# A change to a kernel

A Trainium2 kernel in Tile. Each change is traced through the code before it is run; then its result is given, and at the end why.

## The inputs

From the reference program:

~~~python
D_MODEL = 2048
BATCH = 1
SEQ = 512
DEPTH = 1
HEAD_DIM = 64
MIX_WIDTH = D_MODEL
N_HEADS_A = (MIX_WIDTH // 2) // HEAD_DIM
N_HEADS_B = (MIX_WIDTH // 2) // HEAD_DIM
WIDTH_A = N_HEADS_A * HEAD_DIM
WIDTH_B = N_HEADS_B * HEAD_DIM
IN_WIDTH = 4 * WIDTH_A + 4 * WIDTH_B
DILATED_CONFIGS = ((128, 1), (512, 4), (2048, 16))
NUM_BUCKETS = 32
T5_MAX_DISTANCE = 1024
GRID_W = 64
NA_ROWS = 8
NA_COLS = 16
NA_COL_BLOCKS = GRID_W // NA_COLS
NA_KEY_COLS = 2 * NA_COLS
DEEPNORM_ALPHA = (2.0 * DEPTH) ** 0.25
DEEPNORM_BETA = (8.0 * DEPTH) ** -0.25
LN_EPS = 1e-5
NEG_INF = -1e30
kernel_name = "hybrid_dilated_neighbourhood_encoder"
_drawn_inputs = setup_inputs
def setup_inputs(seed: int = 0) -> dict:
    key = jax.random.key(seed)
    ks = jax.random.split(key, 7)
    x = jax.random.normal(ks[0], (BATCH, SEQ, D_MODEL), jnp.float32)
    col_scale = np.ones((IN_WIDTH,), np.float32)
    col_scale[2 * WIDTH_A:3 * WIDTH_A] = DEEPNORM_BETA
    col_scale[4 * WIDTH_A + 2 * WIDTH_B:4 * WIDTH_A + 3 * WIDTH_B] = DEEPNORM_BETA
    w_in = (jax.random.normal(ks[1], (DEPTH, D_MODEL, IN_WIDTH), jnp.float32)
            * D_MODEL ** -0.5 * jnp.asarray(col_scale))
    w_out = jax.random.normal(ks[2], (DEPTH, MIX_WIDTH, D_MODEL), jnp.float32) * (MIX_WIDTH ** -0.5 * DEEPNORM_BETA)
    t5_bias = jax.random.normal(ks[3], (NUM_BUCKETS, N_HEADS_A), jnp.float32) * 0.5
    na_rpb = jax.random.normal(ks[4], (DEPTH, N_HEADS_B, 2 * NA_ROWS - 1, 2 * NA_COLS - 1), jnp.float32) * 0.5
    ln_gain = 1.0 + 0.05 * jax.random.normal(ks[5], (DEPTH, D_MODEL), jnp.float32)
    ln_bias = 0.02 * jax.random.normal(ks[6], (DEPTH, D_MODEL), jnp.float32)
    return {"x": x, "w_in": w_in, "w_out": w_out, "t5_bias": t5_bias,
            "na_rpb": na_rpb, "ln_gain": ln_gain, "ln_bias": ln_bias}
def setup_inputs(seed=0):
    import zlib
    import numpy as np
    out = dict(_drawn_inputs(seed))
    spreads = {}
    factors = {'t5_bias': 7.82, 'na_rpb': 6.29, 'ln_bias': 2.785}
    for name, (base, spread) in spreads.items():
        noise = np.random.default_rng([zlib.crc32(name.encode()), seed]).standard_normal(out[name].shape)
        drawn = base * np.exp(spread * noise) if base else spread * noise
        out[name] = __import__('jax').numpy.asarray(drawn.astype(out[name].dtype))
    for name, factor in factors.items():
        out[name] = (out[name] * factor).astype(out[name].dtype)
    return out
~~~

## The kernel

This version passes the check below. Parts that the changes do not touch are left out, as marked.

~~~python
import numpy as np
import concourse.bass as bass
import concourse.tile as tile
from concourse import mybir
F32 = mybir.dt.float32
F32R = mybir.dt.float32r
BF16 = mybir.dt.bfloat16
AF = mybir.ActivationFunctionType
ALU = mybir.AluOpType
D = 2048
S = 512
H = 16
KT = D // 128
PAIRS = 8
# ... lines 15 to 20 left out
ROW = 1024
WARM = 6
HALF = 256
# ... lines 24 to 30 left out
def _bucket_rows():
    delta = np.arange(-511, 512)
    n = np.abs(delta)
    mult = (n <= 64) * 1.0 + (n <= 256) * (n % 4 == 0) + (n % 16 == 0)
    rows = np.zeros((33, ROW), np.float32)
    rows[_buckets(delta), np.arange(1023)] = -1.0
# ... lines 37 to 48 left out
def _view(t, offset, dims):
    return bass.AP(tensor=t.tensor, offset=t.offset + offset, ap=dims)
BLOCKS = (("k", 0), ("q", 0), ("v", 0), ("k", 1), ("q", 1), ("v", 1))
ORDER = [(m % 2, m // 2) for m in range(2 * PAIRS)]
EARLY, MID = 4, 4
AWAKE = 9
BIAS = ((0, 24), (192, 32), (448, 24))
BW = 640
def hybrid_layer(tc, xT, xn, w_in, w_early, w_mid, w_gate, w_out, t5x, brow, rpb, cmask, eye, gain, lbias, out):
    nc = tc.nc
    from contextlib import ExitStack
    with ExitStack() as ctx:
        const = ctx.enter_context(tc.tile_pool(name="const", bufs=1))
        arena = ctx.enter_context(tc.tile_pool(name="arena", bufs=1))
        small = ctx.enter_context(tc.tile_pool(name="small", bufs=4))
        dram = ctx.enter_context(tc.tile_pool(name="dram", bufs=1, space=bass.MemoryType.DRAM))
        pacc = ctx.enter_context(tc.tile_pool(name="pacc", bufs=4, space=bass.MemoryType.PSUM))
        pss = ctx.enter_context(tc.tile_pool(name="pss", bufs=2, space=bass.MemoryType.PSUM))
        pst = ctx.enter_context(tc.tile_pool(name="pst", bufs=2, space=bass.MemoryType.PSUM))
        def f(ap):
            return ap.bitcast(F32)
        def split(raw, hi, lo):
            nc.scalar.activation(hi, raw, AF.Copy)
            nc.vector.tensor_tensor(lo, raw, f(hi), ALU.subtract)
        sizes = {"x": 1024, "s": 2048, "c": 1024, "n": 512, "r": 1024, "h": 1024, "t": 1024, "b": 1152, "u": 1024}
        def slot(tag, dtype=F32, name=None):
            return arena.tile([128, sizes[tag[0]]], dtype, name=name or tag, tag=tag)
        class Ring:
            def __init__(self, *tags):
                self.tags, self.n = tags, 0
            def next(self, name, dtype=F32):
                tag = self.tags[self.n % len(self.tags)]
                self.n += 1
                return slot(tag, dtype, name)
        def bank(pool, name):
            tag = {id(pacc): "acc", id(pss): "sc", id(pst): "pt"}[id(pool)]
            return pool.tile([128, 512], F32, name=name, tag=tag)
        halves = Ring(*(f"h{i}" for i in range(6)))
        ring_b = Ring("b0", "b1")
        def load_split(ring, src, width=1024):
            raw = ring.next("wraw")[:, :width]
# ... lines 90 to 95 left out
        idle = bank(pss, "sc")
        for _ in range(WARM):
# ... lines 98 to 106 left out
        y_d = dram.tile([PAIRS, 128, 2, S], F32, name="y_d")
        t_d = dram.tile([4, 4, 128, 1024], F32, name="t_d")
        rc_d = dram.tile([2 * PAIRS, 8, 128], F32, name="rc_d")
        v_d = [dram.tile([PAIRS, 128, 4, 256], F32, name=f"v{g}_d") for g in range(2)]
        def prep_a():
# ... lines 112 to 116 left out
            row = ring_b.next("bias")
            def rows():
# ... lines 119 to 132 left out
        def prep_b(g):
            held = []
            def rows():
# ... lines 136 to 160 left out
        X = [slot(f"x{k}", F32R, f"xk{k}").rearrange("p (s q) -> p s q", s=2) for k in range(KT)]
# ... lines 162 to 166 left out
        def operand(i, k):
            src, off = {1: (X, 0), 7: (X, HALF), 2: (X, 0), 4: (X, HALF), 5: (A5, 0), 6: (A6, 0), 3: (A3, 0)}[i]
# ... lines 169 to 213 left out
        def plain_block(src):
            ring = Ring("r8", "r9", "t4", "t5", "t6", "t7")
            sums = Ring("t0", "t1")
            accs = [bank(pacc, "acc") for _ in range(EARLY)]
            width = 128 * EARLY
            def mms(n, k, w, j, c=slice(0, S)):
                h, l = X[k][:, 0, c], X[k][:, 1, c]
                m = slice(128 * j, 128 * j + 128)
                acc = accs[j][:, c]
# ... lines 223 to 225 left out
            raws, last = [], []
            for i in range(8):
                xr = slot(f"r{i}", F32, "xraw")[:, :1024].rearrange("p (s q) -> p s q", s=2)
                raws.append(xr)
                for s in range(2):
                    k, n = i + 8 * s, 2 * i + s
                    if n == 0:
                        raw = ring.next("wraw")
# ... lines 234 to 284 left out
        def strassen_block(src, kind, g, hooks):
            base = len(jobs)
            units, tiles = (2, 1) if kind == "s" else (4, 2)
            def load(q, tags):
                def run():
                    for u in range(units):
                        raw = slot(tags[u], F32, "braw")
# ... lines 292 to 295 left out
            def product(i, pool, q, other=None, onto=None):
                accs = [] if onto is None else onto
                first, skip = onto is None, onto is not None
                def add(u):
                    if other is not None:
                        nc.vector.tensor_tensor(raws[q][u], raws[q][u], raws[other][u], ALU.add)
                def high(u):
                    h = halves.next("wh", F32R)
                    nc.scalar.activation(h, raws[q][u], AF.Copy)
                    return h
                def low(u, h):
                    l = halves.next("wl", F32R)
                    nc.vector.tensor_tensor(l, raws[q][u], f(h), ALU.subtract)
                    return h, l
                def run(u, h, l):
                    if u == 0 and first:
                        accs.extend(bank(pool, "acc") for _ in range(tiles))
                    if kind == "s":
                        for kk in range(4):
                            k = 4 * u + kk
                            ah, al = operand(i, k)
                            for n in range(2):
                                c = slice(256 * kk + 128 * n, 256 * kk + 128 * n + 128)
                                o = accs[0][:, HALF * n:HALF * n + HALF]
                                nc.tensor.matmul(o, h[:, c], ah, start=first and k == 0 and n == 0, stop=False, skip_group_check=skip)
                                nc.tensor.matmul(o, h[:, c], al, start=False, stop=False, skip_group_check=skip)
                                nc.tensor.matmul(o, l[:, c], ah, start=False, stop=k == 7 and n == 1, skip_group_check=skip)
                    for t in range(2 if kind != "s" else 0):
                        for kk in range(2):
                            k = 2 * u + kk
                            ah, al = operand(i, k)
                            c = slice(512 * kk, 512 * kk + 512)
                            q = slice(128 * t, 128 * t + 128)
                            nc.tensor.matmul(accs[t], ah[:, q], h[:, c], start=first and k == 0, stop=False, skip_group_check=skip)
                            nc.tensor.matmul(accs[t], al[:, q], h[:, c], start=False, stop=False, skip_group_check=skip)
                            nc.tensor.matmul(accs[t], ah[:, q], l[:, c], start=False, stop=k == 7, skip_group_check=skip)
                    if u == units - 1:
                        next(hooks, lambda: None)()
                jobs.extend((lambda u=u: add(u), lambda u=u: high(u), lambda h, u=u: low(u, h),
                             lambda h, l, u=u: run(u, h, l)) for u in range(units))
                return accs
            def at(product_, u, fn):
                behind.setdefault(base + units * product_ + u, []).append(fn)
# ... lines 339 to 346 left out
            p1 = product(1, pss, 0)
            p5 = product(5, pacc, 0, 1)
# ... lines 349 to 363 left out
            def combine_(t):
                r1, u3, w, c22 = (pair(n)[t] for n in ("r1", "u3", "w", "c22"))
# ... lines 366 to 368 left out
            def last(name, t):
                r1, w = pair("r1")[t], pair("w")[t]
# ... lines 371 to 377 left out
            home = {"c22": "c22", "c11": "u3", "c12": "r1", "c21": "w"}
# ... lines 379 to 384 left out
            def put(name, ch, half, t):
                o = p1[t] if name == "c11" else pair(home[name])[t]
                if kind == "v":
                    store_v(g, ch, half, t, o)
                    return
                sg = vst.next("sg")[:, :512]
                silu(sg, o)
                for n in range(2):
                    nc.sync.dma_start(sg_d[EARLY + 2 * ch + n][:, HALF * half:HALF * half + HALF], sg[:, HALF * n:HALF * n + HALF])
# ... lines 394 to 402 left out
        def run_blocks():
            ready = []
            for n in range(-4, len(jobs) + 8):
# ... lines 406 to 414 left out
                if 0 <= n < len(jobs):
                    jobs[n][3](*ready.pop(0))
        def sum_weights(n, u, kk):
            c, two = slice(512 * kk, 512 * kk + 512), []
            def load():
                two.extend(slot(f"b{m}", F32, "wsum")[:, :1024].rearrange("p (s q) -> p s q", s=2) for m in range(2))
                for m, q in enumerate((0, 8, 12, 4)):
                    nc.gpsimd.dma_start(two[m // 2][:, m % 2], w_out[q + u][:, c])
            def put(m):
                a, b = two
                o, p = ((a[:, 0], a[:, 1]), (a[:, 1], b[:, 0]), (b[:, 0], a[:, 0]), (b[:, 1], b[:, 0]))[m]
                nc.vector.tensor_tensor(o, o, p, ALU.add)
                nc.gpsimd.dma_start(t_d[m][u][:, c], o)
            behind.setdefault(n, []).append(load)
            for m in range(4):
                behind.setdefault(n + (5, 7, 8, 9)[m], []).append(lambda m=m: put(m))
        plain_block(w_early)
        tables = [lambda: None] * 4 + prep_b(0) + prep_b(1)
        hooks = {0: [lambda: None, prep_a()] + [lambda h=h: prep_heads(h) for h in range(0, 16, 4)], **dict(zip((1, 2, 3), (tables[:7], tables[7:14], tables[14:])))}
        for i, (kind, g) in enumerate(BLOCKS):
            strassen_block(w_in[16 * i:16 * i + 16], kind, g, iter(hooks.get(i, ())))
            if i == 0:
                for k in range(8):
                    behind.setdefault(4 + k, []).append(lambda k=k: split(late[k // 4][:, k % 4], A3[k][:, 0], A3[k][:, 1]))
            if i == 3:
                strassen_block(w_mid, "s", None, iter(()))
        for n, start in enumerate((93, 103, 113, 123, 133, 143, 153, 163)):
            sum_weights(start, n // 2, n % 2)
        with tc.manual_schedule(engines={mybir.EngineType.PE, mybir.EngineType.DVE, mybir.EngineType.Activation}):
            run_blocks()
        back = slot("s0", F32, "xback").rearrange("p (k q) -> p k q", k=8)
        for k in range(8):
            nc.sync.dma_start(back[:, k], xT[2 * k][:, HALF:])
            split(back[:, k], X[k][:, 0, HALF:], X[k][:, 1, HALF:])
        sg_out, sg_ring, rc_ring, y_ring = Ring("n6"), Ring("n8", "n9"), Ring("n10"), Ring("n5", "n7", "n11")
        stream = [w_gate[i] for i in range(2 * (2 * PAIRS - EARLY - MID))] + [w_out[8 * dc + u] for dc in (2, 3) for u in range(4)]
        left = [0] * len(stream)
        stream += [w_out[u] for u in range(4)]
        raw_ring, raws, ready, lows_due = Ring("r8", "r9", "c0", "c1"), [], [], []
        step, tasks = [-PROLOGUE], {}
        held = []
        def later(k, fn, dve=False):
            tasks.setdefault(step[0] + k, []).append((fn, dve))
        def prepare():
            while lows_due:
                low = lows_due.pop(0)
                low()
                held[:] = [h for h in held if h[1] is not low]
            while stream and len(raws) < 4:
                raws.append(raw_ring.next("wraw"))
                nc.sync.dma_start(raws[-1], stream.pop(0))
            if not left:
                return
            left.pop()
            raw = raws.pop(0)
            h, l = halves.next("wh", F32R), halves.next("wl", F32R)
            ready.append((h, l))
            later(1, lambda: nc.scalar.activation(h, raw, AF.Copy))
            def low():
                if not done:
                    nc.vector.tensor_tensor(l, raw, f(h), ALU.subtract)
                    done.append(True)
            done = []
            lows_due.append(low)
            later(1 if step[0] % 4 else 2, low, 1)
        def next_weight():
            prepare()
            return ready.pop(0)
        s_ring, p_ring = Ring("n0", "n1"), Ring("n2", "n3", "n4")
        orders = "p (h b q) -> p b h q", "p (b h q) -> p b h q"
        def gate_unit(j):
            acc = bank(pacc, "acc")
            for u in range(2):
                wh, wl = next_weight()
                for n, (w, s) in enumerate(((wh, 0), (wh, 1), (wl, 0))):
                    for k in range(8):
                        nc.tensor.matmul(acc, w[:, k * 128:k * 128 + 128], X[8 * u + k][:, s],
# ... lines 492 to 494 left out
            def second():
                nc.vector.scalar_tensor_tensor(sg, sg, 1.0, acc, op0=ALU.add, op1=ALU.mult)
                nc.gpsimd.dma_start(sg_d[j], sg)
            later(0, lambda: nc.scalar.activation(sg, acc, AF.Tanh, scale=0.5))
            later(1, second, 1)
        lows = []
        for i in range(2):
            ql = slot(f"t{4 * i + 3}", F32R, "ql").rearrange("p (a n) -> p a n", a=2)
            nc.gpsimd.memset(f(ql), 0.0)
            lows.append(ql)
        def load_kq(i):
            g, j = ORDER[i]
            t0 = 4 * (i % 2)
            kt = slot(f"t{t0}", F32R, "k").rearrange("p (a n) -> p a n", a=2)
            qt = slot(f"t{t0 + 1}", F32R, "q").rearrange("p (a n) -> p a n", a=2)
            ql = lows[i % 2]
            nc.sync.dma_start(f(kt.rearrange("p a n -> p (a n)")), k_d[g][j].rearrange("c s a q -> (c s) (a q)"))
            for a in range(2):
                nc.sync.dma_start(f(qt[:, a]), _view(q_d[g], (256 * j + 64 * a) * S, [[S, 64], [0, 2], [1, S]]))
            nc.sync.dma_start(f(ql[0:128:2]), q_d[g][j][1].rearrange("(a c) q -> c a q", a=2))
            loaded[i] = qt, ql, kt
        def load_v(i):
            g, j = ORDER[i]
            vv = slot(f"t{4 * (i % 2) + 2}", F32R, "vv").rearrange("p (b e) -> p b e", b=4)
            if g == 0:
                nc.sync.dma_start(f(vv.rearrange("p b e -> p (b e)")), v_d[g][j].rearrange("p b e -> p (b e)"))
            else:
                at = j * 128 * 1024
                for p0, c0, n, col, blk in ((0, 0, 4, 8, 0), (64, 0, 3, 0, 1), (64, 3, 1, 0, 0)):
                    nc.sync.dma_start(f(vv[p0:p0 + 64, c0:c0 + n].rearrange("p b e -> p (b e)")),
                                      _view(v_d[g], at + 1024 * col + 256 * blk,
# ... lines 526 to 530 left out
        def softmax(sc, bias, n, grp, i, col, to=0, p=None):
            s = s_ring.next("s")
            p = p_ring.next("p") if p is None else p
            mn = small.tile([128, 1], F32, name="mn", tag="mn")
            if col == 0:
                dens[i] = small.tile([128, 8], F32, name="den", tag="den")
            den = dens[i][:, col:col + 1]
            flat = (s[:, :n], sc[:, :n])
            if grp == 1:
                flat = (t.rearrange("p (r c) -> p r c", r=8) for t in flat)
            nc.vector.tensor_tensor_reduce(*flat, bias, 1.0, 3e38, ALU.add, ALU.min, mn)
# ... lines 542 to 551 left out
        two, outers = [slot(f"b{i}", F32, "biases") for i in range(2)], []
        for t in two:
            outers.append((t[:, 640:896], t[:, 896:1152]))
            nc.gpsimd.memset(t[:, 640:704], 0.0)
            nc.gpsimd.memset(t[:, 1088:1152], 0.0)
        def load_bias(h):
            g, _, _, hg = head(h)
# ... lines 559 to 562 left out
        def scores(n):
            h, b = divmod(n, 4)
            g, i, a, _ = head(h)
            qt, ql, kt = loaded[i]
            cols = slice(128 * b, 128 * b + 128)
            sc = bank(pss, "sc")
            o, ko = sc, kt[:, a]
            if g:
                rows = "p (r w) -> p r w"
                c0, w = COLS[b]
                o = sc[:, :8 * w].rearrange(rows, r=8)
                ko = ko.rearrange(rows, r=8)[:, :, c0:c0 + w]
            nc.tensor.matmul(o, qt[:, a, cols], ko, start=True, stop=False)
            nc.tensor.matmul(o, ql[:, a, cols], ko, start=False, stop=True)
            if g == 0:
                p, exponent = softmax(sc, biases[h][:, 48 - 16 * b:560 - 16 * b], 512, 0, i, 4 * a + b)
# ... lines 579 to 582 left out
            p, exponent = softmax(sc, biases[h][:, at:at + 8 * w].rearrange(rows, r=8), 8 * w, 1, i, 4 * a + b,
# ... lines 584 to 586 left out
        def turn(n):
            h, b = divmod(n, 4)
            p, nch = probs.pop(n)
            if b == 0:
                turned[h] = slot("s0", F32R, "th"), slot("s1", F32R, "tl")
            pt = bank(pst, "pt").rearrange("p (k q) -> p k q", k=4)
# ... lines 593 to 598 left out
            nc.scalar.activation(th, pt[:, :nch], AF.Copy)
# ... lines 600 to 602 left out
        def values(h):
            g, i, a, _ = head(h)
            vv = vs[i]
            pv = bank(pss, "pv")
            parts = near if g else full
            for m, src in enumerate(turned.pop(h)):
                for n, (kc, q0, q1, at) in enumerate(parts):
                    o, w = pv[:, q0:q1], src[:, at:at + q1 - q0]
                    if g and kc == 3:
                        o = pv.rearrange("p (b q) -> p b q", b=4)[:, 0::3]
                        w = src[:, 0:1024].rearrange("p (s q) -> p s q", s=8)[:, 0::7]
                    nc.tensor.matmul(o, vv[:, kc, a], w, start=m == 0 and n == 0, stop=m == 1 and n == 3)
            if a == 0:
                yt[i] = y_ring.next("y")
            me, other = slice(64 * a, 64 * a + 64), slice(64 - 64 * a, 128 - 64 * a)
            return pv[me], pv[other], yt[i][me], tmp[me]
# ... lines 619 to 628 stand in the diff
                rc = rc_ring.next("rc")
# ... lines 630 to 636 stand in the diff
        def gated(i):
            y = yt[i].rearrange("p (h q) -> p h q", h=2)
            def divide():
                nc.vector.tensor_tensor(yt[i], yt[i], rcs[i], ALU.mult)
                divided.add(i)
                later(0, high)
            def high():
                t = slot(y_tags[i], F32R, "yk").rearrange("p (h s q) -> p h s q", h=2, s=2)
                yk.append(t)
                nc.scalar.activation(t[:, :, 0], y, AF.Copy, scale=0.5)
                nc.gpsimd.dma_start(y_d[i % PAIRS][:, i // PAIRS], yt[i])
                hold(2, lambda: low(t))
            def low(t):
                nc.vector.scalar_tensor_tensor(t[:, :, 1], y, 0.5, f(t[:, :, 0]), op0=ALU.mult, op1=ALU.subtract)
                split_y.add(i)
            hold(2, divide)
        y_tags = [f"r{i}" for i in range(8)] + [f"x{i}" for i in range(6)] + ["x14", "x15"]
        yk, z, split_y, divided = [], [], set(), set()
        st = [small.tile([128, 4 + i // 3, 6], F32, name=f"st{i}", tag=f"st{i}", bufs=1) for i in range(4)]
        def out_mms(acc, t, u, wh, wl, first, last, part=slice(0, 512)):
            c = slice(t % 2 * 128, t % 2 * 128 + 128)
            for kk in range(2):
                k = 2 * u + kk
                assert k in split_y
                wk = slice(kk * 512 + part.start, kk * 512 + part.stop)
                for n, (s, w) in enumerate(((0, wh), (1, wh), (0, wl))):
                    nc.tensor.matmul(acc[:, part], yk[k][:, t // 2, s, c], w[:, wk], start=first and kk == 0 and n == 0,
                                     stop=last and kk == 1 and n == 2)
                    yield
        xl = {}
        def put(dc, t, acc, op=ALU.add):
            nc.vector.scalar_tensor_tensor(z[t][dc], xl[t, dc], ALPHA, acc, op0=ALU.mult, op1=op)
        def load_x(t):
            two = slot(f"x{7 + 2 * t}", F32, "xl").rearrange("p (d q) -> p d q", d=2)
            xl[t, 2], xl[t, 3] = two[:, 0], two[:, 1]
            nc.sync.dma_start(two.rearrange("p d q -> p (d q)"), xn[128 * t:128 * t + 128, 1024:2048])
        def out_first(dc):
            if dc == 2:
                for t in range(4):
                    two = slot(f"x{6 + 2 * t}", F32, f"z{t}").rearrange("p (s q) -> p s q", s=2)
                    z.append([None, None, two[:, 0], two[:, 1]])
            accs = []
            for u in range(4):
                wh, wl = next_weight()
                for t in range(4):
                    if u == 0:
                        accs.append(bank(pacc, "acc"))
                    yield from out_mms(accs[t], t, u, wh, wl, u == 0, u == 3)
                    if u == 3 and dc == 2:
                        later(0, lambda t=t: put(dc, t, accs[t]))
                    elif u == 3:
                        at(1 + t, lambda t=t: put(dc, t, accs[t]))
# ... lines 689 to 693 left out
        tmp, row = (lambda t: (t[:, :512], t[0:8, 512:640]))(slot("u0", F32, "tmp"))
        filler = fillers()
        def fill(n):
            for _ in range(n):
                next(filler, None)
        def hold(rank, fn):
            held.insert(sum(r <= rank for r, _ in held), (rank, fn))
        def behind_min(n):
            for _ in range(min(n, len(held))):
                held.pop(0)[1]()
        def close():
            for fn, dve in tasks.pop(step[0], ()):
                if dve and 0 <= step[0]:
                    hold(dve, fn)
                else:
                    fn()
            step[0] += 1
# ... lines 711 to 718 stand in the diff
            W[m] = slot(f"t{m % 4}", F32, "lraw") if m % 8 > 3 else raw_ring.next("lraw")
            nc.sync.dma_start(W[m], late_tiles[m])
        def factor(i, k):
            if i in (1, 2, 4):
                k += 8 if i != 1 else 0
                assert k in split_y
                o = yk[k][:, 1 if i == 4 else 0]
            else:
                assert (i, k) in cut_y
                o = {7: yk[k][:, 1], 5: c1[k]}.get(i)
                if i in (3, 6):
                    o = c23[k][:, :, slice(0, HALF) if i == 6 else slice(HALF, S)]
            return o[:, 0], o[:, 1]
        def convert(m):
            def high():
                h = halves.next("wh", F32R)
                nc.scalar.activation(h, W[m], AF.Copy)
                return h
            def low(h):
                l = halves.next("wl", F32R)
                nc.vector.tensor_tensor(l, W[m], f(h), ALU.subtract)
                return h, l
            if m + 8 < len(late_tiles):
                at(len(jobs) - 1, lambda: fetch(m + 8))
            return high, low
        def product(i, pool, m0, upon=None):
            accs = [] if upon is None else upon
            first, skip = upon is None, upon is not None
            def run(w, u):
                if u == 0 and first:
                    accs.extend(bank(pool, "acc") for _ in range(2))
                for t in range(2):
                    for kk in range(2):
                        k = 2 * u + kk
                        ah, al = factor(i, k)
                        c = slice(512 * kk, 512 * kk + 512)
                        m = slice(128 * t, 128 * t + 128)
                        for n, (a, b) in enumerate(((ah, w[0]), (al, w[0]), (ah, w[1]))):
                            nc.tensor.matmul(accs[t], a[:, m], b[:, c], start=first and k == 0 and n == 0, stop=n == 2 and k == 7,
                                             skip_group_check=skip)
            for u in range(4):
                jobs.append((*convert(m0 + u), lambda w, u=u: run(w, u)))
            return accs
        def second_half(dc, m0):
            accs, now = [], []
            def run(w, u, ts):
                for t in ts:
                    if u == 4:
                        accs.append(bank(pacc, "acc"))
                    for _ in out_mms(accs[t], t, u, *w, u == 4, u == 7):
                        pass
            def first(w, u):
                now[:] = [w]
                run(w, u, (0, 1))
            for u in range(4, 8):
                jobs.append((*convert(m0 + u - 4), lambda w, u=u: first(w, u)))
                jobs.append((None, None, lambda w, u=u: run(now[0], u, (2, 3))))
            return accs
        def project(n):
            if n + 2 < len(jobs) and jobs[n + 2][0]:
                h = jobs[n + 2][0]()
# ... lines 780 to 786 stand in the diff
                fn()
            if n + 2 < len(jobs):
                ready_w.append(jobs[n + 2][1](h) if jobs[n + 2][0] else None)
            if n >= 0:
                jobs[n][2](ready_w.pop(0))
                close()
        yr, xr = Ring("b0", "b1"), Ring("n8", "n9", "n10", "n11")
        c01r, c23r = Ring("n8", "n9"), Ring("n10", "n11")
# ... lines 795 to 801 stand in the diff
            nc.vector.tensor_tensor(a, y4[:, 0:2], y4[:, 1::2], ALU.subtract)
            nc.vector.tensor_tensor(b[:, 0], a[:, 1], y4[:, 0], ALU.subtract)
            nc.vector.tensor_tensor(b[:, 1], y4[:, 2], b[:, 0], ALU.add)
            c1.append(slot(c1_tags[i], F32R, "c1").rearrange("p (s q) -> p s q", s=2))
            if i < 4 and i % 2 == 0:
                t = slot(f"s{i // 2}", F32R, "c23").rearrange("p (n s q) -> p n s q", n=2, s=2)
                c23.extend((t[:, 0], t[:, 1]))
            elif i >= 4:
                c23.append(slot(f"x{2 * i - 1}", F32R, "c23").rearrange("p (s q) -> p s q", s=2))
            cut_y[i] = [(a[:, 0], yk[i][:, 1]), (a[:, 1], c1[i]), (b.rearrange("p n q -> p (n q)"), c23[i])]
        def high_y(i):
            for src, to in cut_y[i]:
                nc.scalar.activation(to[:, 0], src, AF.Copy, scale=0.5)
        def low_y(i):
            for src, to in cut_y[i]:
                nc.vector.scalar_tensor_tensor(to[:, 1], src, 0.5, f(to[:, 0]), op0=ALU.mult, op1=ALU.subtract)
            cut_y.update(((p, i), True) for p in (7, 5, 6, 3))
        def late_x(dc, t):
            xl[t, dc] = xr.next("xl")
            nc.sync.dma_start(xl[t, dc], xn[128 * t:128 * t + 128, 512 * dc:512 * dc + 512])
        def home(tag, dc, *ts):
            two = slot(tag, F32, "z").rearrange("p (s q) -> p s q", s=2)
            for m, t in enumerate(ts):
                z[t][dc] = two[:, m]
        def onto(dc, t, acc):
            nc.vector.tensor_tensor(z[t][dc], acc, z[t][dc], ALU.add)
        def stats(dc, t):
            nc.vector.bn_stats(st[t][:, dc], z[t][dc])
        def done(dc, t, acc):
            onto(dc, t, acc)
            stats(dc, t)
        gb, bb, wts, parts = [], [], {}, {}
        def copy(name, tag, t, acc):
            if name not in parts:
                two = slot(tag, F32, "part")[:, :1024].rearrange("p (s q) -> p s q", s=2)
                parts[name] = [two[:, 0], two[:, 1]]
            nc.scalar.activation(parts[name][t], acc[t], AF.Copy)
        def gains():
            for tiles, src, first, some in ((gb, gain, 0, range(4)), (bb, lbias, 1, (3,))):
                for i in some:
                    t = slot(f"n{first + i}", F32, "gain")
                    nc.sync.dma_start(t, _view(src, 512 * i, [[0, 128], [1, 512]]))
# ... lines 844 to 850 stand in the diff
                for _ in out_mms(acc, t, u, *wts[u], u == 4, u == 7):
                    pass
            accs3[t] = acc
        def finish(dc, t, acc, part=slice(0, 512), n=None):
            nc.vector.tensor_tensor(z[t][dc][:, part], acc[:, part], z[t][dc][:, part], ALU.add)
            nc.vector.bn_stats(st[t][:, dc if n is None else n], z[t][dc][:, part])
        def norm(t):
            mv = small.tile([128, 2], F32, name="mv", tag="mv")
            rs = small.tile([128, 1], F32, name="rs", tag="rs")
            nm = small.tile([128, 1], F32, name="nm", tag="nm")
            def centre(i):
                zt = z[t][i]
                nc.vector.scalar_tensor_tensor(zt, zt, mv[:, 0:1], gb[i], op0=ALU.subtract, op1=ALU.mult)
# ... lines 864 to 874 stand in the diff
            nc.vector.reciprocal(rs, rs)
            rescale(1)
# ... lines 877 to 896 stand in the diff
            at(n, lambda i=i: combine_y(i))
            at(n + 1, lambda i=i: high_y(i))
            at(n + 2, lambda i=i: low_y(i))
        at(16, lambda: home("t4", 0, 0, 1))
        at(22, lambda: home("t6", 1, 0, 1))
        at(29, lambda: home("t5", 1, 2, 3))
# ... lines 903 to 910 stand in the diff
            at(24, lambda t=t: late_x(1, t + 2))
            at(26, lambda t=t: late_x(0, t + 2))
# ... lines 913 to 924 stand in the diff
        engines = {mybir.EngineType.PE, mybir.EngineType.SP, mybir.EngineType.DVE, mybir.EngineType.Activation, mybir.EngineType.Pool}
        with tc.manual_schedule(engines=engines):
            prepare()
            for _ in range(3):
                close()
            while step[0] < 0:
                fill(7)
                close()
            for n in range(132):
                b, i = n % 4, n // 8
                mixing = n % 4 == 2 and 6 <= n <= 130
                amount = ((4, 5, 3, 5) if n < 80 else (4, 4, 3, 4))[b]
                if b == 0 and n < 124:
                    load_bias(n // 4 + 1)
# ... lines 939 to 945 left out
                if mixing:
# ... lines 947 to 951 left out
                    nc.scalar.activation(t, theirs, AF.Copy)
                    nc.vector.tensor_tensor(y, mine, t, ALU.add)
# ... lines 954 to 964 left out
                if n >= 8 and n % 8 == 0:
                    later(0, lambda i=i: nc.vector.reciprocal(dens[i - 1], dens[i - 1]))
                if n >= 8 and n % 8 == 2:
                    share(i - 1)
                if n >= 8 and n % 8 == 4:
                    later(0, lambda i=i: gate(i - 1), 4)
                if n % 8 == 1 and 2 <= i < 2 * PAIRS:
                    gated(i - 2)
                if n % 8 == 7 and i >= 2 * PAIRS - 1:
                    gated(i - 1)
                if n >= 80 and n % 4 == 0 and n < 96:
                    load_x((n - 80) // 4)
                if n == 125:
                    while stream:
                        raws.append(raw_ring.next("wraw"))
                        nc.sync.dma_start(raws[-1], stream.pop(0))
# ... lines 981 to 1004 stand in the diff
            rs = small.tile([128, 1], F32, name="rs", tag="rs")
# ... lines 1006 to 1015 stand in the diff
                queue = queues.pop(0)
                queues.append(queue)
                queue.dma_start(out[384:512, 512 * i + part.start:512 * i + part.stop], zt)
            whole = slice(0, 512)
            nc.vector.reciprocal(rs, rs)
            nc.vector.scalar_tensor_tensor(nm, mv[:, 0:1], -1.0, rs, op0=ALU.mult, op1=ALU.mult)
            nc.vector.tensor_copy(nms[:, 0:2], nm.to_broadcast([128, 2]))
            nc.vector.tensor_tensor(nms[:, 2:3], nm, f(nms[:, 0:1]), ALU.subtract)
            flat = bank(pst, "pt")[0:8, 0:128]
            nc.tensor.transpose(flat, f(nms), ident)
            shifts = []
            left = slot("h0", F32R, "lnleft")[0:8, 0:128]
            nc.scalar.activation(left, flat, AF.Copy)
            for i in (2, 0, 1):
                c = bank(pacc, "acc")
                nc.tensor.matmul(c, left[0:5], rows[i][0:5], start=True, stop=True)
                shifts.append(c)
            centre(3)
            rescale(3, whole, bb[0])
            rescale(2, whole, shifts[0])
# ... lines 1036 to 1065 stand in the diff
def _weights(w_in, w_out):
    w = w_in.reshape(KT, 128, 8192)
    def wide(m, c):
        a = m[:, :, c:c + 512].reshape(8, 2, 128, 512)
        return a.transpose(0, 2, 1, 3).reshape(8, 128, 1024)
    def narrow(c):
        a = w[:, :, c:c + 128].reshape(2, 8, 128, 128)
        return a.transpose(0, 2, 1, 3).reshape(2, 128, 1024)
    order = [i + 8 * s for i in range(8) for s in range(2)]
    gate = [4096 * g + 3072 + 128 * j for g, j in ORDER]
    early = np.concatenate([w[order][:, :, c:c + 128] for c in gate[:EARLY]], axis=2)
    blocks = []
    for kind, g in BLOCKS:
        c = 4096 * g + 1024 * "qkv".index(kind)
        half = [w[8 * i:8 * i + 8, :, c + 512 * j:c + 512 * j + 512].reshape(4, 2, 128, 512) for i in range(2) for j in range(2)]
        blocks.append(np.concatenate(half).transpose(0, 2, 1, 3).reshape(16, 128, 1024))
    wo = w_out.reshape(KT, 128, D)[[8 * g + j for g, j in ORDER]]
    mid = []
    for i in range(2):
        for j in range(2):
            a = np.concatenate([w[8 * i:8 * i + 8, :, c:c + 128] for c in gate[EARLY + 2 * j:EARLY + 2 * j + 2]], axis=2)
            mid.append(a.reshape(2, 4, 128, 256).transpose(0, 2, 1, 3).reshape(2, 128, 1024))
    return (np.concatenate(blocks), early, np.concatenate(mid), np.concatenate([narrow(c) for c in gate[EARLY + MID:]]),
            np.concatenate([wide(wo, 512 * i) for i in range(4)]))
def kernel(x, w_in, w_out, t5_bias, na_rpb, ln_gain, ln_bias):
    import concourse.bacc as _bacc
    from concourse.bass_utils import run_bass_kernel_spmd as _run
    x, w_in, w_out, t5_bias, na_rpb, ln_gain, ln_bias = (
        np.asarray(a) for a in (x, w_in, w_out, t5_bias, na_rpb, ln_gain, ln_bias))
    xs = x.reshape(8, 4, 16, D).transpose(1, 0, 2, 3).reshape(S, D)
    wi, we, wm, wg, wo = _weights(w_in[0], w_out[0])
    arrays = {
# ... lines 1098 to 1103 left out
        "w_out": wo,
# ... lines 1105 to 1109 left out
        "gain": np.ascontiguousarray(ln_gain.reshape(1, D)),
        "lbias": np.ascontiguousarray(ln_bias.reshape(1, D)),
# ... lines 1112 to 1122 left out
~~~

## The check

Each version is built for the chip and then run in the instruction-level simulator with its race detector on. The run must end, and the outputs must be finite and agree with the reference within bounds. A version can fail by a data race, a semaphore race, a deadlock, NaN or inf, wrong values, a read of memory that it has not written, or a refusal by the build. The simulator fills memory that was never written with NaN and refuses most reads of bytes that still belong to an earlier tile. Tile gives a tile its slot at its first write; tiles of one tag take their slots in the order in which the code first writes them, while other ready work may be reordered; a deadlock over slots is found when the kernel is built.

## Change 1, to the kernel above

~~~diff
--- before.py
+++ after.py
@@ -619,10 +619,6 @@
         def share(i):
             turn8 = bank(pst, "pt")[0:8, 0:128]
             nc.tensor.transpose(turn8, dens[i], ident)
-            def send():
-                nc.scalar.activation(row, turn8, AF.Copy)
-                nc.gpsimd.dma_start(rc_d[i], row)
-                later(1, spread)
             def spread():
                 while held and i > 0 and i - 1 not in divided:
                     behind_min(1)
@@ -630,7 +626,9 @@
                 for a in range(2):
                     nc.gpsimd.dma_start(rc[64 * a:64 * a + 64], _view(rc_d, 1024 * i + 512 * a, [[0, 64], [1, 512]]))
                 rcs[i] = rc
-            later(0, send)
+            nc.scalar.activation(row, turn8, AF.Copy)
+            nc.gpsimd.dma_start(rc_d[i], row)
+            later(1, spread)
         def gate(i):
             yp = yt[i].rearrange(orders[1], b=4, h=2)
             nc.vector.tensor_tensor(yp, yp, sgs[i].rearrange(orders[0], b=4, h=2), ALU.mult)
@@ -711,8 +709,8 @@
         W, jobs, at_job, ready_w = {}, [], {}, []
         c1, c23, cut_y = [], [], {}
         late_tiles = [w_out[m] for m in (*range(8), *range(20, 24))]
-        late_tiles += [t_d[m][u] for m in (2, 0, 1) for u in range(4)]
-        late_tiles += [w_out[m] for m in (*range(12, 16), *range(28, 32))] + [t_d[3][u] for u in range(4)]
+        late_tiles += [t_d[m][u] for m in (2, 0, 1) for u in range(4)] + [w_out[m] for m in range(12, 16)]
+        late_tiles += [t_d[3][u] for u in range(4)] + [w_out[m] for m in range(28, 32)]
         def at(n, *fns):
             at_job.setdefault(n, []).extend(fns)
         def fetch(m):
@@ -780,7 +778,7 @@
             if n >= 0:
                 if n == 0:
                     later(0, lambda: gate(2 * PAIRS - 1), 4)
-                if n == 3:
+                if n == 5:
                     gated(2 * PAIRS - 1)
                 behind_min(99)
             for fn in at_job.pop(n, ()):
@@ -795,7 +793,7 @@
         c1_tags = ("n0", "n1", "n2", "n3", "n4", "n6", "n5", "n7")
         def again(i):
             cut_y[i] = yr.next("ysum")[:, :1024].rearrange("p (n q) -> p n q", n=4)
-            nc.sync.dma_start(cut_y[i].rearrange("p n q -> p (n q)"), y_d[i].rearrange("p n q -> p (n q)"))
+            nc.gpsimd.dma_start(cut_y[i].rearrange("p n q -> p (n q)"), y_d[i].rearrange("p n q -> p (n q)"))
         def combine_y(i):
             y4 = cut_y[i]
             a, b = (r.next("csum").rearrange("p (n q) -> p n q", n=2) for r in (c01r, c23r))
@@ -844,7 +842,7 @@
                     tiles.append(t)
         def last_weight(u):
             wts[u + 4] = [slot(f"r{2 * u + m}", F32R, "wlast") for m in range(2)]
-            split(W[28 + u], *wts[u + 4])
+            split(W[32 + u], *wts[u + 4])
         def third(t):
             acc = bank(pacc, "acc")
             for u in range(4, 8):
@@ -864,11 +862,11 @@
             def rescale(i):
                 zt = z[t][i]
                 if t == 2 and i == 3:
-                    nc.vector.scalar_tensor_tensor(zt, zt, rs, bb[0], op0=ALU.mult, op1=ALU.add)
+                    last.append(lambda: nc.vector.scalar_tensor_tensor(zt, zt, rs, bb[0], op0=ALU.mult, op1=ALU.add))
                 else:
                     nc.scalar.activation(zt, zt, AF.Copy, scale=rs)
                     nc.gpsimd.dma_start(zt, _view(lbias, 512 * i, [[0, 128], [1, 512]]), accum_op=ALU.add)
-                nc.sync.dma_start(out[t * 128:t * 128 + 128, 512 * i:512 * i + 512], zt)
+                last.append(lambda: nc.sync.dma_start(out[t * 128:t * 128 + 128, 512 * i:512 * i + 512], zt))
             nc.vector.bn_aggr(mv, st[t])
             nc.scalar.activation(rs, mv[:, 1:2], AF.Sqrt, bias=eps)
             centre(1)
@@ -877,20 +875,39 @@
             for i in (0, 2, 3):
                 centre(i)
                 rescale(i)
-        accs3 = {}
+            while last and t < 2:
+                last.pop(0)()
+        def load_shift():
+            raw = slot("u0", F32, "lnraw")
+            for i, src in enumerate((gain, lbias)):
+                nc.sync.dma_start(raw[:, 12 * i:12 * i + 12].rearrange("p (c j) -> p c j", c=3),
+                                  _view(src, 0, [[4, 128], [512, 3], [1, 4]]))
+            rows.append(raw)
+        def split_shift():
+            parts = slot("s0", F32R, "lnparts")
+            split(rows.pop()[:, :24], parts[:, :24], parts[:, 24:48])
+            rows.append(parts)
+        def spread_shift():
+            parts = rows.pop()
+            groups = slot("s1", F32R, "lnrows")
+            rows.extend(groups[:, 512 * i:512 * i + 512] for i in range(3))
+            for r, at_ in enumerate((0, 24, 0, 12, 36)):
+                for c in range(3):
+                    nc.sync.dma_start(f(rows[c][r:r + 1]), f(parts[:, at_ + 4 * c:at_ + 4 * c + 4]))
+        accs3, last = {}, []
         p1 = product(1, pss, 0)
         p2 = product(2, pst, 4)
         o2 = second_half(2, 8)
         product(6, None, 12, p1)
-        p5 = product(5, pst, 16)
+        p5 = product(5, pacc, 16)
         product(7, None, 20, p1)
-        p3 = product(3, pacc, 24)
+        p3 = product(3, pst, 24)
+        product(4, None, 28, p1)
         for t in range(2):
             jobs.extend(((None, None, lambda w, t=t: third(t)), (None, None, lambda w: None)))
         for u in range(4):
-            at(29 + u, lambda u=u: last_weight(u))
-        product(4, None, 32, p1)
-        starts = (4, 6, 7, 9, 11, 12, 14, 15)
+            at(31 + u, lambda u=u: last_weight(u))
+        starts = (4, 6, 7, 9, 10, 12, 13, 14)
         for i, n in enumerate(starts):
             at(starts[i - 2] + 1 if i > 1 else 0, lambda i=i: again(i))
         for i, n in enumerate(starts):
@@ -903,8 +920,10 @@
         at(24, gains)
         for t in range(2):
             at(4 + t, lambda t=t: copy("r1", "u0", t, p1))
-            at(15, lambda t=t: late_x(0, t), lambda t=t: late_x(1, t))
-            at(17 + t, lambda t=t: put(0, t, parts["r1"][t]), lambda t=t: done(0, t, p2[t]))
+            at(18, lambda t=t: late_x(0, t), lambda t=t: late_x(1, t))
+            at(17 + t, lambda t=t: onto(2, t, o2[t]))
+            at(20 + t, lambda t=t: stats(2, t), lambda t=t: put(0, t, parts["r1"][t]))
+            at(21 + t, lambda t=t: done(0, t, p2[t]))
             at(20 + t, lambda t=t: copy("w", "b0", t, p1))
             at(22 + t, lambda t=t: put(1, t, parts["w"][t], ALU.subtract))
             at(24 + t, lambda t=t: onto(1, t, p5[t]))
@@ -913,12 +932,18 @@
             at(28 + t, lambda t=t: copy("u", "b1", t, p1))
             at(29 + t, lambda t=t: put(1, t + 2, parts["u"][t], ALU.subtract), lambda t=t: done(1, t + 2, p5[t]))
             at(32 + t, lambda t=t: done(1, t, p3[t]))
-        for t in range(4):
-            at((21, 22, 23, 25)[t], lambda t=t: done(2, t, o2[t]))
-        at(34, lambda: done(3, 0, accs3[0]), lambda: norm(0))
-        at(36, lambda: done(3, 1, accs3[1]), lambda: norm(1))
-        for i in (2, 1):
-            at(33 - i, lambda i=i: nc.vector.tensor_tensor(z[3][i], z[3][i], gb[i], ALU.mult))
+            at(36, lambda t=t: put(0, t + 2, p1[t]), lambda t=t: stats(0, t + 2))
+        for t in (2, 3):
+            at(24 + t, lambda t=t: done(2, t, o2[t]))
+        at(36, lambda: home("t7", 0, 2, 3))
+        at_job[36].insert(0, at_job[36].pop())
+        at(38, lambda: done(3, 0, accs3[0]), lambda: norm(0))
+        for i, n in ((2, 34), (1, 35), (0, 37)):
+            at(n, lambda i=i: nc.vector.tensor_tensor(z[3][i], z[3][i], gb[i], ALU.mult))
+        rows = []
+        at(30, load_shift)
+        at(34, split_shift)
+        at(35, spread_shift)
         load_kq(0)
         load_bias(0)
         load_v(0)
@@ -981,24 +1006,12 @@
                     W.update(enumerate(raws))
                     for m in range(4, 8):
                         fetch(m)
-                if n in (129, 131):
-                    project((n - 133) // 2)
+                if n in (127, 129):
+                    project((n - 131) // 2)
                 close()
             fill(400)
             for n in range(len(jobs)):
                 project(n)
-        def shift_rows():
-            raw, parts = slot("u0", F32, "lnraw"), slot("s0", F32R, "lnparts")
-            for i, src in enumerate((gain, lbias)):
-                nc.sync.dma_start(raw[:, 12 * i:12 * i + 12].rearrange("p (c j) -> p c j", c=3),
-                                  _view(src, 0, [[4, 128], [512, 3], [1, 4]]))
-            split(raw[:, :24], parts[:, :24], parts[:, 24:48])
-            groups = slot("s1", F32R, "lnrows")
-            groups = [groups[:, 512 * i:512 * i + 512] for i in range(3)]
-            for r, at in enumerate((0, 24, 0, 12, 36)):
-                for c in range(3):
-                    nc.sync.dma_start(f(groups[c][r:r + 1]), f(parts[:, at + 4 * c:at + 4 * c + 4]))
-            return groups
         def last_norm(rows):
             t = 3
             mv = small.tile([128, 2], F32, name="mv", tag="mv")
@@ -1006,10 +1019,12 @@
             nm = small.tile([128, 1], F32, name="nm", tag="nm")
             nc.vector.bn_aggr(mv, st[t])
             nc.scalar.activation(rs, mv[:, 1:2], AF.Sqrt, bias=eps)
+            for fn in last:
+                fn()
             def centre(i):
                 zt = z[t][i]
                 nc.vector.scalar_tensor_tensor(zt, zt, mv[:, 0:1], gb[i], op0=ALU.subtract, op1=ALU.mult)
-            queues = [nc.sync, nc.scalar]
+            queues = [nc.scalar, nc.sync]
             def rescale(i, part, by):
                 zt = z[t][i][:, part]
                 nc.vector.scalar_tensor_tensor(zt, zt, rs, by, op0=ALU.mult, op1=ALU.add)
@@ -1036,30 +1051,26 @@
             rescale(0, whole, shifts[1])
             for part in (slice(0, 256), slice(256, 512)):
                 rescale(1, part, shifts[2][:, part])
-        rows = shift_rows()
-        nms = small.tile([128, 8], F32R, name="nms", bufs=1)
-        nc.gpsimd.memset(f(nms), 1.0)
-        for t in (2, 3):
-            acc = bank(pacc, "acc")
-            cuts = (slice(0, 256), slice(256, 512)) if t == 3 else (slice(0, 512),)
-            accs = [acc] if len(cuts) == 1 else [acc, bank(pss, "sc")]
-            for o, part in zip(accs, cuts):
-                for u in range(4, 8):
-                    list(out_mms(o, t, u, *wts[u], u == 4, u == 7, part))
-            if t == 3:
-                idle = bank(pss, "sc")
-                for _ in range(AWAKE):
-                    nc.tensor.matmul(idle, yk[8][:, 0, 0, 0:128], wts[4][0][:, 0:512], start=True, stop=True)
-            with tc.manual_schedule(engines={mybir.EngineType.DVE}):
+        with tc.manual_schedule(engines=engines):
+            nms = small.tile([128, 8], F32R, name="nms", bufs=1)
+            nc.gpsimd.memset(f(nms), 1.0)
+            for t in (2, 3):
+                acc = bank(pacc, "acc")
+                cuts = (slice(0, 256), slice(256, 512)) if t == 3 else (slice(0, 512),)
+                accs = [acc] if len(cuts) == 1 else [acc, bank(pss, "sc")]
+                for o, part in zip(accs, cuts):
+                    for u in range(4, 8):
+                        list(out_mms(o, t, u, *wts[u], u == 4, u == 7, part))
                 if t == 2:
-                    home("t7", 0, 2, 3)
-                    for m in range(2):
-                        put(0, m + 2, p1[m])
-                        stats(0, m + 2)
-                    nc.vector.tensor_tensor(z[3][0], z[3][0], gb[0], ALU.mult)
+                    done(3, 1, accs3[1])
+                    norm(1)
+                else:
+                    idle = bank(pss, "sc")
+                    for _ in range(AWAKE):
+                        nc.tensor.matmul(idle, yk[8][:, 0, 0, 0:128], wts[4][0][:, 0:512], start=True, stop=True)
                 for m, part in enumerate(cuts):
                     finish(3, t, accs[m], part, 3 + m)
-                if t < 3:
+                if t == 2:
                     norm(t)
                 else:
                     last_norm(rows)
~~~

### Trace

1. The diff, in order.
 - `share`: `send` goes away. The copy into `row` (tag u0) and the DMA to `rc_d[i]` are issued at once, and `spread` is queued one step later.
 - `late_tiles`: `w_out[12:16]` stays at 24..27, `t_d[3]` moves to 28..31, `w_out[28:32]` to 32..35.
 - `project`: `gated(15)` moves from n == 3 to n == 5.
 - `again`: loads go from the sync queue to the gpsimd queue.
 - `last_weight` reads `W[32 + u]`.
 - `norm`: output DMAs and one rescale go to the list `last`.
 - `load_shift`, `split_shift`, `spread_shift` replace `shift_rows` (tags u0, s0, s1).
 - `p5` moves to pacc and `p3` to pst. Product 4 is placed before `third`. `starts` changes.
 - `at(...)` numbers change. `home("t7")` moves to 36.
 - `project(-2)` and `project(-1)` run at n = 127 and 129.
 - The tail is placed under `manual_schedule` with all five engines.

2. Job numbers. p1 holds 0..3, p2 4..7, o2 8..15 (two entries per u), product 6 16..19, p5 20..23, product 7 24..27, p3 28..31, product 4 32..35, `third` 36..39. Do the weights follow? Product 3 converts m 24..27 = `w_out[12:16]`, and product 4 converts 28..31 = `t_d[3]`. `convert(24 + u)` is traced with `len(jobs)` = 28 + u, so `fetch(32 + u)` sits at job 27 + u, after the conversion of `W[24 + u]` in `project(26 + u)`. `last_weight(u)` at 31 + u reads it. Its targets r0..r7 held `yk[0..7]`, last read by product 7 in job 27. Indices and lifetimes agree.

3. PSUM. Does p5 in pacc find two banks? o2 fills all four in jobs 8 and 9. `onto(2, t, o2[t])` at 17 and 18 reads the first two for the last time, and p5 starts at 20. p2 is last read at 21 and 22, and p3 takes pst at 28. `third` at 36 and 38 follows the reads of `o2[2]`, `o2[3]` at 26 and 27. In the tail, t = 2 and t = 3 take p5's banks (read for the last time at 29, 30) or the bank freed at 38. p1 is last read by `put(0, t + 2, p1[t])` at 36, before the tail's two pss tiles. The bank count closes at four, two and two.

4. Half-weight ring at 127 and 129. Six tags make three pairs, so `project(-2)` reuses the third-last filler pair. Printed fill amounts give 340 up to n = 79 and 15 per four steps after. The prologue length and the fill call lie in lines left out, so the exact count cannot be closed. Nothing printed shows a clash.

5. `share` for the last pair. n = 130 is 16 * 8 + 2, so `share(15)` runs there, and `later(1, spread)` puts `spread` in the close of n = 131. It takes `rc = rc_ring.next("rc")`, and `rc_ring` is `Ring("n10")`. Two gpsimd DMAs write rc, and `rcs[15] = rc`. Before it, `behind_min(1)` repeats until 14 is in `divided`; `gated(14)` was called at n = 127, so rc of pair 14 has been read and n10 passes to pair 15 cleanly.

6. Who reads `rcs[15]`, and when? Only `divide`: `nc.vector.tensor_tensor(yt[i], yt[i], rcs[i], ALU.mult)`. It is held by `gated(15)`. In the main loop `gated(i - 2)` at n % 8 == 1 reaches 13 at n = 121, and `gated(i - 1)` at n = 127 handles 14. The next n % 8 == 7 would be 135, outside `range(132)`. So `gated(15)` is called only in `project(5)`, where `behind_min(99)` traces the divide.

7. Does the later divide still serve its consumers? In `project(5)` the divide queues `high`, which `close()` runs, and `low` is traced by `behind_min(99)` of `project(6)`. Job 7 of p2 needs k = 15 in `split_y`; it is there. `again(7)` is at `starts[5] + 1` = 13, after the y_d write at step 5. The data reaches p2 in time.

8. Does anything take n10 between step 131 and job 5? `c01r, c23r = Ring("n8", "n9"), Ring("n10", "n11")`. `starts[0]` is 4, so `combine_y(0)` is traced in `project(4)`. It takes a on n8 and b on n10 through `r.next("csum")`, and its second instruction, `nc.vector.tensor_tensor(b[:, 0], a[:, 1], y4[:, 0], ALU.subtract)`, is the first write of b. Both tiles come from arena, which has `bufs=1`, so tag n10 has one slot.

9. Orders put together. VectorE is among the engines of the manual schedule, so its instructions keep code order. In that order b's first write (job 4) precedes `divide` of pair 15 (job 5). The write of b needs slot n10, which is released only when every accessor of rc is done, and the last accessor is that divide behind it on the same engine. With `gated` at 3 the divide was traced before job 4; at 5 the order is reversed. No other printed ring gives b a different tag, since this is the first `c23r.next`.

10. Neighbouring tags on the same move. `yt[15]` is the sixteenth take of `Ring("n5", "n7", "n11")`, thus n5; `c1_tags[6]` = n5 is taken at job 13, after `low` at 6. `yt[14]` is on n11, and `combine_y(1)` takes n11 at job 6, after pair 14's work. `sgs[15]` is last read by the gate in `project(1)`, before n9 is taken. Only n10 conflicts.

11. Remaining places, briefly. `load_shift` takes u0 at 30 after `parts["r1"]` is read at 20 and 21. s0 and s1 carry `c23[0..3]`, last read by p3 in jobs 28 and 29, before 34 and 35. `again` on the gpsimd queue reads y_d written by gpsimd DMAs; queue order does not order data, as the Trainium skill's page "DMA: Bandwidth & Descriptors" warns, but Tile tracks the y_d tile and supplies the wait.

12. Weighing. The n10 cycle depends on no timing: VectorE's fixed order asks for the slot before the instruction that frees it. It is met while slots are assigned, before any value is computed. The forecast is a deadlock over slots, found at the build.

Verdict before the run: it deadlocks (chance of passing: 4 in 100).

### Result

The version deadlocked.

~~~text
DeadlockException: Deadlock detected!
Tile ysum_8654 (needed by I-8655, InstDMACopy from kernel.py::796) is waiting for a slot of tag 'b0' of pool 'arena' (bufs=1); all of that tag's slots are held by ysum_8541.
Tile lraw_8652 (needed by I-8653, InstDMACopy from kernel.py::718) is waiting for a slot of tag 't2' of pool 'arena' (bufs=1); all of that tag's slots are held by lraw_8435.
Tile csum_8624 (needed by I-8626, InstTensorTensor from kernel.py::801) is waiting for a slot of tag 'n10' of pool 'arena' (bufs=1); all of that tag's slots are held by rc_8534.
If the tiles on a line above must be live at the same time, raise bufs= for their tag or give some of them another tag.
  line 1129, in kernel: with tile.TileContext(nc, schedule_with_timeline_sim=True) as tc:
~~~

## Trying a fix

Steps 8 and 9 found this fault: `csum_8624` waits for n10, held by `rc_8534`, whose divide comes later on VectorE. The b0 and t2 lines follow from it. The first `c23r` take must use n11, already free by step 10, which keeps `gated` at 5.

~~~diff
--- before.py
+++ after.py
@@ -790,5 +790,5 @@
                 close()
         yr, xr = Ring("b0", "b1"), Ring("n8", "n9", "n10", "n11")
-        c01r, c23r = Ring("n8", "n9"), Ring("n10", "n11")
+        c01r, c23r = Ring("n8", "n9"), Ring("n11", "n10")
         c1_tags = ("n0", "n1", "n2", "n3", "n4", "n6", "n5", "n7")
         def again(i):
~~~

`combine_y(0)` in job 4 now takes n11, freed with pair 14; `combine_y(1)` in job 6 takes n10 after the divide in job 5. Later takes alternate as before, each after the older tile's `low_y`, and `late_x` starts at 18, after the last one at 16. No space is added. The remaining risk is a fault in the moved tail that the deadlock hid; the printed bank and tag lifetimes there agree. Chance of passing: 87 in 100.

The patched version passed the check.

The pass confirms that n11 is free for b in job 4 and that the moved tail hid no second fault. The patch cures the fault at no cost in printed order or space; the patched version was not run on a chip. "already free by step 10" is loose: that step speaks of job 6, and `behind_min(99)` stands under `if n >= 0:`, so it does not run in `project(-2)` or `project(-1)`. Pair 14's divide is traced at the latest by `spread` of pair 15 at step 131, and `behind_min(99)` in `project(0)` and `project(1)` traces its `low` if that is still held, both ahead of job 4. Moving `gated` back to 3 would mend it too, giving up that line.

## Why change 1 failed

The deciding rule is the stated slot rule joined to the code's fixed VectorE order: with `bufs=1`, a tile's first write must not stand ahead of the last use of the tile that holds its slot, on one engine under `manual_schedule`. The kernel before the change had the same ring order, but `gated` at 3 put the divide ahead of job 4.

On a chip. The build stops while the instructions are being ordered, so no program exists and nothing reaches a chip.

The trace in hindsight. The forecast was right. Step 9 decided it, from steps 6 and 8, which hold. Step 4 rested on left-out lines and left the half-weight count open; the patched version's pass shows no clash there under the check, though the count itself stays open. The trace did not list the b0 and t2 waits, which follow from the same stall. It named no second fault, and the run of the patched version showed none.

To carry over. When a change moves a reader to a later job under a manual schedule, check for each tag it reads whether a later tile that needs the same slot is first written by an instruction now ahead of it on the same engine, or by one that the reader waits for through another engine. With one slot, as here, that is the next tile of the tag.
